# A change to a kernel

A Trainium2 kernel in raw Bass. Each change is traced through the code before it is run; then its result is given, and at the end why.

## The inputs

From the reference program:

~~~python
D_MODEL = 1024
BATCH = 1
SEQ = 1024
DEPTH = 1
RET_HEADS = 8
RET_QK = 64
RET_V = 64
RET_WIDTH = RET_HEADS * RET_V
DIFF_HEADS = 4
DIFF_QK = 64
DIFF_V = 2 * DIFF_QK
DIFF_WIDTH = DIFF_HEADS * DIFF_V
MIX_WIDTH = RET_WIDTH + DIFF_WIDTH
W_RQ = RET_HEADS * RET_QK
W_RK = RET_HEADS * RET_QK
W_RV = RET_WIDTH
W_RG = RET_WIDTH
W_DQ = DIFF_HEADS * 2 * DIFF_QK
W_DK = DIFF_HEADS * 2 * DIFF_QK
W_DV = DIFF_WIDTH
IN_WIDTH = W_RQ + W_RK + W_RV + W_RG + W_DQ + W_DK + W_DV
IN_SPLITS = (W_RQ, W_RQ + W_RK, W_RQ + W_RK + W_RV, W_RQ + W_RK + W_RV + W_RG,
             W_RQ + W_RK + W_RV + W_RG + W_DQ, W_RQ + W_RK + W_RV + W_RG + W_DQ + W_DK)
CHUNK = 128
Q_BLOCK = 128
ROPE_BASE = 10000.0
SUBLN_EPS = 1e-5
LN_EPS = 1e-5
N_EXPERTS = 16
N_GROUPS = 4
EXPERTS_PER_GROUP = N_EXPERTS // N_GROUPS
TOP_K = 2
D_EXPERT = 512
ALPHA = (2 * DEPTH) ** 0.25
BETA = (8 * DEPTH) ** -0.25
N_MOD = 6
kernel_name = 'hybrid_retention_diffattn_moe_deepnorm_adaln'
~~~

The reference program's inputs, by name, type and shape:

~~~text
x: float32 [1, 1024, 1024]
c: float32 [1, 1024]
w_ada: float32 [1, 1024, 6144]
b_ada: float32 [1, 6144]
w_in: float32 [1, 1024, 3584]
w_out: float32 [1, 1024, 1024]
lambda_q1: float32 [1, 64]
lambda_k1: float32 [1, 64]
lambda_q2: float32 [1, 64]
lambda_k2: float32 [1, 64]
diff_subln: float32 [1, 128]
ln_mix_g: float32 [1, 1024]
ln_mix_b: float32 [1, 1024]
ln_ffn_g: float32 [1, 1024]
ln_ffn_b: float32 [1, 1024]
router_w: float32 [1024, 16]
router_b: float32 [16]
w_gate: float32 [1, 16, 1024, 512]
w_up: float32 [1, 16, 1024, 512]
w_down: float32 [1, 16, 512, 1024]
~~~

## The kernel

This version passes the check below. Parts that the changes do not touch are left out, as marked.

~~~python
import math
from contextlib import ExitStack
import concourse.bass as bass
from concourse import mybir
P = 128
D = 1024
S = 1024
NT = S // P
KC = D // P
H = 512
RET_H, DH = 8, 64
PAIRS = RET_H // 2
DIFF_H = 4
NE, NG, EPG = 16, 4, 4
DE = 512
FK = DE // P
MAX_TILES = (2 * S + NE * (P - 1)) // P
IDX_TILES = MAX_TILES + 1
assert IDX_TILES == 1 << 5 and P == 1 << 7
ALPHA = 2.0 ** 0.25
EPS = 1e-5
NEG = -1e30
BIG = 8192.0
LAMBDA_INIT = 0.8 - 0.6 * math.exp(0.0)
CONST_PARTS = [("ident", P), ("causal", P), ("neg_mask", P), ("before", P), ("cos", NT * 32), ("sin", NT * 32),
               ("v_decay", RET_H), ("q_decay", RET_H), ("chunk_decay", PAIRS), ("lower", EPG * EPG), ("steps", NT - 1)]
CONST_AT = {}
# ... lines 28 to 31 left out
CONST_W = _at
RING = 3
RQ, RK, RV, RG, DQ, DK, DV = range(7)
BLOCKS = [("ada", 0), ("ada", 1), ("ada", 2), ("ada", 3), ("in", RQ), ("in", RK), ("ada", 6), ("in", RV), ("ada", 7),
          ("in", RG), ("ada", 8), ("in", DV), ("ada", 9), ("in", DQ), ("ada", 4), ("in", DK), ("ada", 5), ("ada", 10),
          ("ada", 11), ("out", 0), ("out", 1)]
ADA_ORDER = [b for k, b in BLOCKS if k == "ada"]
PROJ_ORDER = [b for k, b in BLOCKS if k == "in"]
def slot_use(kind, b):
    n = BLOCKS.index((kind, b))
    return n % RING, n // RING + 1
def build(nc, x, c, w_ada, b_ada, w_in, w_out, lq1, lk1, lq2, lk2, subln, mix_g, mix_b, ffn_g, ffn_b, router_w,
          router_b, w_gate, w_up, w_down, consts, token_ids, out):
    f32, i32 = mybir.dt.float32, mybir.dt.int32
    ALU, ACT, AX = mybir.AluOpType, mybir.ActivationFunctionType, mybir.AxisListType
    z_rows = nc.dram_tensor("z_rows", (S, D), f32)
    slot_ids = nc.dram_tensor("slot_ids", (IDX_TILES * P, 1), i32)
    y_rows = nc.dram_tensor("y_rows", (MAX_TILES * P, D), f32)
# ... lines 50 to 54 left out
    with ExitStack() as ctx:
        def sb(name, shape, dt=f32):
            return ctx.enter_context(nc.sbuf_tensor(name, shape, dt))
        def sem(name):
            return ctx.enter_context(nc.semaphore(name))
        ring = [sb(f"ring{i}", [P, KC, H]) for i in range(RING)]
        A = sb("region_a", [P, 8192])
        B = sb("region_b", [P, 8192])
        C = sb("region_c", [P, 8192])
        M = sb("region_m", [P, 8192])
        V = sb("region_v", [P, 4096])
# ... lines 66 to 72 left out
        ts_i = sb("ts_i", [1, NE + 1], i32)
        def const(name):
            a, b = CONST_AT[name]
            return cst[:, a:b]
        ident = const("ident")
        cos_t = const("cos").rearrange("p (t a) -> p t a", t=NT)
        sin_t = const("sin").rearrange("p (t a) -> p t a", t=NT)
        hT = A[:].rearrange("p (k s) -> p k s", k=KC)
        probs = A[:, 0:4096].rearrange("p (b c n) -> p b c n", b=2, c=2)
        aT = A[:, 4096:6144].rearrange("p (b n) -> p b n", b=2)
        x1 = A[:].rearrange("p (t d) -> p t d", t=NT)
        xn = B[:].rearrange("p (t d) -> p t d", t=NT)
        rqT = B[:, 0:4096].rearrange("p (c s) -> p c s", c=PAIRS)
        rkT = B[:, 4096:8192].rearrange("p (c s) -> p c s", c=PAIRS)
        dqT, dkT = rqT, rkT
        rk = C[:, 0:4096].rearrange("p (t n) -> p t n", t=NT)
        vs = C[:, 4096:8192].rearrange("p (t n) -> p t n", t=NT)
        g1b = C[:, 0:1024]
        xr = C[:, 1024:3072].rearrange("p (b d) -> p b d", b=2)
        u = C[:, 3072:5120].rearrange("p (b d) -> p b d", b=2)
        z = C[:, 5120:7168].rearrange("p (b d) -> p b d", b=2)
        mixT = C[:, 7168:8192].rearrange("p (k n) -> p k n", k=KC)
        xg = C[:, 0:1024]
        hgT = C[:, 1024:2048].rearrange("p (k n) -> p k n", k=KC)
        sg = C[:, 2048:2560]
        he = C[:, 2560:3072]
        heT = C[:, 3072:3584].rearrange("p (k n) -> p k n", k=FK)
        yb = C[:, 3584:4608]
# ... lines 101 to 118 left out
        def cols(a, n):
            return small[:, a:a + n]
# ... lines 121 to 143 left out
        psum = ctx.enter_context(nc.psum_tensor("psum", [P, 8, H], f32))
        def bank(i):
            return psum[:, i, :]
        def bank2(i):
            return psum[:, i:i + 2, :].rearrange("p b n -> p (b n)")
# ... lines 149 to 163 left out
        hT_dve, proj_done, rot_ready, rotT_done = (
            sem("hT_dve"), sem("proj_done"), sem("rot_ready"), sem("rotT_done"))
        rotT_stored, rs_done, rp_ready, ro_done = (
            sem("rotT_stored"), sem("rs_done"), sem("rp_ready"), sem("ro_done"))
        ro_free, kv_done, state_ready, rvar_ready = (
            sem("ro_free"), sem("kv_done"), sem("state_ready"), sem("rvar_ready"))
# ... lines 170 to 195 left out
        y_out, yg_free, fvar, fstd = (
            sem("y_out"), sem("yg_free"), sem("fvar"), sem("fstd"))
        frstd, fn_ready, ffn_in, dve_step = (
            sem("frstd"), sem("fn_ready"), sem("ffn_in"), sem("dve_step"))
        pool_step = (
            sem("pool_step"))
        av_free = sem("av_free")
        y_zeroed = sem("y_zeroed")
        passed = sem("passed")
        x_in = [sem(f"x_in{i}") for i in range(NT)]
        proj_free = [sem(f"proj_free{i}") for i in range(2)]
        s_done = [sem(f"s_done{i}") for i in range(2)]
        exp_done = [sem(f"exp_done{i}") for i in range(2)]
        xr_in = [sem(f"xr_in{i}") for i in range(2)]
        z_out = [sem(f"z_out{i}") for i in range(2)]
        w_ready = [[sem(f"w_ready{q}{j}") for j in range(3)] for q in range(2)]
        y_in = [[sem(f"y_in{b}{j}") for j in range(2)] for b in range(2)]
        out_done = [sem(f"out_done{i}") for i in range(2)]
        block = ctx.enter_context(nc.Block())
# ... lines 215 to 217 left out
        def bc(ap, shape, at):
            for d in at:
                ap = ap.unsqueeze(d)
            return ap.broadcast_to(shape)
        def wait_nonzero(engine, semaphore, count):
            if count > 0:
                engine.wait_ge(semaphore, count)
        def keys(qb):
            return (qb + 1) * P
        def mod_bank(b):
            return bank(2 if b in (0, 1, 2, 3, 6, 7, 8, 9, 4) else 7)
        def used_up(kind, b):
            if kind == "ada":
                return mod_done, ADA_ORDER.index(b) + 1
            if kind == "in":
                return proj_done, NT * (PROJ_ORDER.index(b) + 1)
            return o_done, NT
        @block.sync
        def _(sp):
            for n, (kind, b) in enumerate(BLOCKS):
                s, _ = slot_use(kind, b)
                if n >= RING:
# ... lines 240 to 242 left out
            def load_expert(e, q):
                gate = w_gate[0][bass.ds(e, 1)].rearrange("o (k p) n -> p (o k) n", p=P)
                up = w_up[0][bass.ds(e, 1)].rearrange("o (k p) n -> p (o k) n", p=P)
                down = w_down[0][bass.ds(e, 1)].rearrange("o (k p) n -> p (o k) n", p=P)
                for j, src in enumerate((gate, up, down)):
                    sp.dma_start(exp_w[q][j], src).then_inc(w_ready[q][j], 16)
            sp.wait_ge(mod_done, len(ADA_ORDER))
            sp.wait_ge(s_done[1], NT * DIFF_H)
            load_expert(0, 0)
            sp.wait_ge(o_done, NT)
# ... lines 253 to 260 left out
        def _(pool):
            pool.dma_start(craw, c.rearrange("o (p k) -> (o p) k", k=KC)).then_inc(small_in, 16)
            pool.dma_start(cst[:], consts).then_inc(consts_in, 16)
            pool.dma_start(b12[:], b_ada[0].rearrange("(b n) -> b n", n=H)).then_inc(small_in, 16)
            for i, v in enumerate((lq1, lk1, lq2, lk2)):
                pool.dma_start(lamv[:, i, :], v[0].partition_broadcast(P)).then_inc(small_in, 16)
            pool.dma_start(subg[:], subln[0].partition_broadcast(P)).then_inc(small_in, 16)
            pool.dma_start(rw[:], router_w.rearrange("(k p) e -> p k e", p=P)).then_inc(small_in, 16)
            pool.dma_start(router_bc[:], router_b.partition_broadcast(P)).then_inc(small_in, 16)
            pool.memset(g2b[:], 0.0).then_inc(pool_step, 1)
            pool.wait_ge(pool_step, 1)
            for g in range(NE, MAX_TILES):
                pool.dma_start(y_rows.ap()[g * P:(g + 1) * P, :], g2b[:]).then_inc(y_zeroed, 16)
            pool.wait_ge(av_done, NT * DIFF_H)
            pool.dma_start(ln_g, mix_g[0].partition_broadcast(P)).then_inc(ln_in, 16)
            pool.dma_start(ln_b, mix_b[0].partition_broadcast(P)).then_inc(ln_in, 16)
            pool.wait_ge(ln_in, 32)
            for t in range(NT):
                pool.wait_ge(un_ready, t + 1)
                pool.tensor_tensor(x1[:, t], u[:, t % 2], ln_g, ALU.mult).then_inc(pool_step, 1)
                pool.wait_ge(pool_step, t + 2)
                pool.tensor_tensor(x1[:, t], x1[:, t], ln_b, ALU.add).then_inc(x1_ready, 1)
            pool.wait_ge(x1_ready, NT)
# ... lines 284 to 311 left out
            def final_affine(t):
                pool.wait_ge(fn_ready, t + 1)
                pool.tensor_tensor(fin[:, t % 2, 0], fin[:, t % 2, 0], ln_g, ALU.mult).then_inc(pool_step, 1)
                pool.wait_ge(pool_step, NT + 2 * t + 2)
                if t >= 2:
                    pool.wait_ge(out_done[t % 2], 16 * (t // 2))
                pool.tensor_tensor(fin[:, t % 2, 1], fin[:, t % 2, 0], ln_b, ALU.add).then_inc(pool_step, 1)
                pool.wait_ge(pool_step, NT + 2 * t + 3)
                pool.dma_start(out_v[:, t], fin[:, t % 2, 1]).then_inc(out_done[t % 2], 16)
# ... lines 321 to 335 left out
        def _(act):
# ... lines 337 to 346 left out
            for t in range(NT):
                act.wait_ge(turned, 2 * t + 1)
                for k in range(4):
                    last = nc.scalar.activation(hT[:, k, t * P:(t + 1) * P], bank((2 * t) % 4)[:, k * P:(k + 1) * P],
                                                ACT.Identity, scale=modcol[:, 1, k:k + 1], bias=modcol[:, 0, k:k + 1])
                last.then_inc(hT_act, 1)
            for i in range(2 * NT):
                t = i % NT
                act.wait_ge(rotT_done, i + 1)
                nc.scalar.activation((rqT, rkT)[i // NT][:, :, t * P:(t + 1) * P],
                                     bank(3 + i % 2).rearrange("p (c n) -> p c n", c=PAIRS), ACT.Copy
                                     ).then_inc(rotT_stored, 1)
            def from_projection(g, dst, func=ACT.Copy, scale=1.0):
                act.wait_ge(proj_done, g + 1)
                nc.scalar.activation(dst, bank(g % 2), func, scale=scale).then_inc(proj_free[g % 2], 1)
            for t in range(NT):
                from_projection(3 * NT + t, ret_out[:, t], ACT.Silu)
            for n in range(NT):
                from_projection(4 * NT + n, dv[:, n])
                act.wait_ge(rvar_ready, n + 1)
                nc.scalar.activation(hstd, hvar, ACT.Sqrt, bias=eps_c, scale=1.0 / DH).then_inc(rstd_ready, 1)
            for b, (dst, scale) in enumerate(((dqT, DH ** -0.5), (dkT, 1.0))):
                for j in range(NT):
                    from_projection((5 + b) * NT + j, dst[:, j // 2, (j % 2) * H:(j % 2 + 1) * H], scale=scale)
            def exps(i):
                for q in range(2):
                    act.wait_ge(max_ready, 2 * i + q + 1)
                    if i >= 2:
                        act.wait_ge(aT_done, i - 1)
                    nc.scalar.activation(probs[:, i % 2, q, 0:keys(i // DIFF_H)], bank2(2 * q)[:, 0:keys(i // DIFF_H)],
                                         ACT.Exp, bias=negmax[:, i % 2, q:q + 1], accum_out=zsum[:, i % 2, q:q + 1]
                                         ).then_inc(exp_done[q], 1)
            exps(0)
            for i in range(NT * DIFF_H):
                if i + 1 < NT * DIFF_H:
                    exps(i + 1)
                act.wait_ge(aT_done, i + 1)
                if i >= 2:
                    act.wait_ge(av_done, i - 1)
                nc.scalar.activation(aT[:, i % 2, 0:keys(i // DIFF_H)], bank2(4)[:, 0:keys(i // DIFF_H)], ACT.Copy
                                     ).then_inc(aT_stored, 1)
            act.wait_ge(ssq_ready, NT)
            nc.scalar.activation(ssq, ssq, ACT.Sqrt, bias=eps_c, scale=1.0 / P).then_inc(rms_std, 1)
            def mixed(t):
                b = t % 2
                if t == 0:
                    for n in range(2):
                        act.dma_start(xr[:, n], x_v[:, n]).then_inc(xr_in[n], 16)
                elif t + 1 < NT:
                    wait_nonzero(act, ovar, t)
                    act.dma_start(xr[:, (t + 1) % 2], x_v[:, t + 1]).then_inc(xr_in[(t + 1) % 2], 16)
                act.wait_ge(mixT_done, t + 1)
                wait_nonzero(act, o_done, t)
                nc.scalar.activation(mixT, bank2(0).rearrange("p (k n) -> p k n", k=KC), ACT.Copy).then_inc(mixT_stored, 1)
                act.wait_ge(ovar, t + 1)
                nc.scalar.activation(l_std[:, b:b + 1], aggr[:, b, 1:2], ACT.Sqrt, bias=eps_c).then_inc(ostd, 1)
                act.wait_ge(orstd, t + 1)
                nc.scalar.activation(u[:, b], u[:, b], ACT.Identity, scale=l_rstd[:, b:b + 1], bias=l_nb[:, b:b + 1]
                                     ).then_inc(un_ready, 1)
            def routed(t):
                b = t % 2
                act.wait_ge(zvar, t + 1)
                nc.scalar.activation(z_std[:, b:b + 1], z_aggr[:, b, 1:2], ACT.Sqrt, bias=eps_c).then_inc(zstd, 1)
                act.wait_ge(zrstd, t + 1)
                if t >= 2:
                    act.wait_ge(z_out[b], 16 * (t // 2))
                    act.wait_ge(zT_done, t - 1)
                nc.scalar.activation(z[:, b], x1[:, t], ACT.Identity, scale=z_rstd[:, b:b + 1], bias=z_nb[:, b:b + 1]
                                     ).then_inc(z_ready, 1)
                act.wait_ge(z_ready, t + 1)
                act.dma_start(z_rows.ap()[t * P:(t + 1) * P, :], z[:, b]).then_inc(z_out[b], 16)
                act.wait_ge(zT_done, t + 1)
                wait_nonzero(act, logits_done, t)
                for k in range(4):
                    last = nc.scalar.activation(h2T[:, k], bank(4)[:, k * P:(k + 1) * P], ACT.Identity,
                                                scale=modcol[:, 3, k:k + 1], bias=modcol[:, 2, k:k + 1])
                last.then_inc(h2_act, 1)
            for t in range(NT + 1):
                if t < NT:
                    mixed(t)
                if t >= 1:
                    routed(t - 1)
            act.wait_ge(lmax_ready, 1)
            nc.scalar.activation(r_exp, r_exp, ACT.Exp).then_inc(lexp_done, 1)
            act.wait_ge(starts_ready, 1)
            total = act.value_load(ts_i[0:1, NE:NE + 1], min_val=NE, max_val=MAX_TILES)
            def modulate_gathered():
                for k in range(KC):
                    last = nc.scalar.activation(hgT[:, k], bank2(2)[:, k * P:(k + 1) * P], ACT.Identity,
                                                scale=modcol[:, 3, k:k + 1], bias=modcol[:, 2, k:k + 1])
                last.then_inc(hg_stored, 1)
            act.sem_inc(silu_done, 1)
# ... lines 439 to 449 left out
            for t in range(NT):
# ... lines 451 to 454 left out
                if t >= 2:
                    act.wait_ge(pool_step, NT + 2 * (t - 2) + 3)
                nc.scalar.activation(fin[:, b, 0], x1[:, t], ACT.Identity, scale=l_rstd[:, b:b + 1],
                                     bias=l_nb[:, b:b + 1]).then_inc(fn_ready, 1)
        @block.vector
        def _(dve):
            steps = [0]
            def link(ins):
                steps[0] += 1
                ins.then_inc(dve_step, 1)
                dve.wait_ge(dve_step, steps[0])
            def mark(ins):
                steps[0] += 1
                ins.then_inc(dve_step, 1)
            def wait_marks():
                dve.wait_ge(dve_step, steps[0])
            def statistics(src, st, ag, ready):
                mark(nc.vector.bn_stats(st[:, 0:6], src[:, 0:H]))
                mark(nc.vector.bn_stats(st[:, 6:12], src[:, H:D]))
                wait_marks()
                nc.vector.bn_aggr(ag, st.rearrange("p (s n) -> p s n", s=2)).then_inc(ready, 1)
            def invert(sd, ag, rs, nb, ready):
                link(nc.vector.reciprocal(rs, sd))
                nc.vector.tensor_scalar(nb, ag[:, 0:1], rs, -1.0, ALU.mult, ALU.mult).then_inc(ready, 1)
# ... lines 479 to 494 left out
            def ada_sum(b):
                s, uses = slot_use("ada", b)
                w = ring[s]
                dve.wait_ge(slot_loaded[s], 16 * uses)
                link(nc.vector.tensor_scalar(w[:, 0, :], w[:, 0, :], cond[:, 0:1], None, ALU.mult))
                for k in range(1, KC):
                    ins = nc.vector.scalar_tensor_tensor(out=w[:, 0, :], in0=w[:, k, :], scalar=cond[:, k:k + 1],
                                                         in1=w[:, 0, :], op0=ALU.mult, op1=ALU.add)
                    if k < KC - 1:
                        link(ins)
                ins.then_inc(ada_summed, 1)
            def mod_store(b):
                dve.wait_ge(mod_done, ADA_ORDER.index(b) + 1)
                vec, half = b // 2, b % 2
                if vec in (2, 5):
                    dst = (g1b if vec == 2 else g2b[:, :])[:, half * H:(half + 1) * H]
                    nc.vector.tensor_copy(dst, mod_bank(b)).then_inc(mod_stored, 1)
                else:
                    at, one = {0: (0, 0.0), 1: (1, 1.0), 3: (2, 0.0), 4: (3, 1.0)}[vec]
                    nc.vector.tensor_scalar(modcol[:, at, half * 4:half * 4 + 4], mod_bank(b)[:, 0:4], one, None,
                                            ALU.add).then_inc(mod_stored, 1)
# ... lines 516 to 535 left out
            for i in range(2 * NT):
                t = i % NT
                dve.wait_ge(proj_done, i + 1)
                v = bank(i % 2).rearrange("p (h a d) -> p h a d", h=RET_H, a=2)
                ta = t1.rearrange("p (h a d) -> p h a d", h=RET_H, a=2)
# ... lines 541 to 545 left out
                mark(nc.vector.tensor_tensor(tb[:, :, 0], v[:, :, 1], sin_b, ALU.mult))
                nc.vector.tensor_tensor(tb[:, :, 1], v[:, :, 0], sin_b, ALU.mult).then_inc(proj_free[i % 2], 1)
                wait_marks()
                dve.wait_ge(proj_free[i % 2], i // 2 + 1)
                if 2 <= i < NT:
                    dve.wait_ge(rotT_done, i - 1)
                dst = (qrot[:, t % 2] if i < NT else rk[:, t]).rearrange("p (h a d) -> p h a d", h=RET_H, a=2)
                mark(nc.vector.tensor_tensor(dst[:, :, 0], ta[:, :, 0], tb[:, :, 0], ALU.subtract))
                nc.vector.tensor_tensor(dst[:, :, 1], ta[:, :, 1], tb[:, :, 1], ALU.add).then_inc(rot_ready, 1)
            ada_sum(6)
            for t in range(NT):
                g = 2 * NT + t
                dve.wait_ge(proj_done, g + 1)
                nc.vector.tensor_tensor(vs[:, t].rearrange("p (h d) -> p h d", h=RET_H),
                                        bank(g % 2).rearrange("p (h d) -> p h d", h=RET_H),
                                        bc(const("v_decay"), [P, RET_H, DH], (2,)), ALU.mult
                                        ).then_inc(proj_free[g % 2], 1)
                if t == 4:
                    mod_store(6)
# ... lines 565 to 569 left out
            for n in range(NT):
                dve.wait_ge(rs_done, n + 1)
                wait_nonzero(dve, ro_done, n)
                mark(nc.vector.tensor_tensor(pm[:, 0], bank(3).rearrange("p (c n) -> p c n", c=PAIRS),
                                             bc(const("causal"), [P, PAIRS, P], (1,)), ALU.mult))
                nc.vector.tensor_tensor(pm[:, 1], bank(4).rearrange("p (c n) -> p c n", c=PAIRS),
                                        bc(const("causal"), [P, PAIRS, P], (1,)), ALU.mult).then_inc(rp_ready, 1)
                if n == 4:
                    mod_store(8)
                dve.wait_ge(ro_done, n + 1)
                o = t1.rearrange("p (c r d) -> p c r d", c=PAIRS, r=2)
                oh = t1.rearrange("p (h d) -> p h d", h=RET_H)
# ... lines 582 to 607 left out
                link(nc.vector.reciprocal(hstd, hstd))
                link(nc.vector.tensor_tensor(xc, xc, bc(hstd, [P, RET_H, DH], (2,)), ALU.mult))
                if n == 0:
                    dve.wait_ge(proj_free[0], 4 * NT // 2)
                    dve.wait_ge(proj_free[1], 4 * NT // 2)
                mark(nc.vector.tensor_tensor(ret_out[:, n], t2, ret_out[:, n], ALU.mult))
            for b in (9, 4, 5, 10):
# ... lines 615 to 618 left out
            def maxima(i):
                for q in range(2):
                    dve.wait_ge(s_done[q], i + 1)
                    nc.vector.tensor_reduce(negmax[:, i % 2, q:q + 1], bank2(2 * q)[:, 0:keys(i // DIFF_H)], AX.X, ALU.max,
                                            negate=True).then_inc(max_ready, 1)
            def combine(i):
                b, qb, h = i % 2, i // DIFF_H, i % DIFF_H
                dve.wait_ge(exp_done[0], i + 1)
                dve.wait_ge(exp_done[1], i + 1)
                link(nc.vector.reciprocal(zinv[:, b], zsum[:, b]))
                mark(nc.vector.tensor_copy(r1[:, qb % 2, h:h + 1], zinv[:, b, 0:1]))
                link(nc.vector.scalar_tensor_tensor(out=zinv[:, b, 1:2], in0=zinv[:, b, 1:2], scalar=zsum[:, b, 0:1],
                                                    in1=nlam, op0=ALU.mult, op1=ALU.mult))
                nc.vector.scalar_tensor_tensor(out=probs[:, b, 0, 0:keys(qb)], in0=probs[:, b, 1, 0:keys(qb)],
                                               scalar=zinv[:, b, 1:2], in1=probs[:, b, 0, 0:keys(qb)],
                                               op0=ALU.mult, op1=ALU.add).then_inc(a_ready, 1)
            def heads_out(qb):
                dve.wait_ge(av_done, DIFF_H * (qb + 1))
                o = dif_out[:, qb].rearrange("p (h e) -> p h e", h=DIFF_H)
                nc.vector.tensor_tensor(o, bank(6).rearrange("p (h e) -> p h e", h=DIFF_H),
                                        bc(r1[:, qb % 2], [P, DIFF_H, P], (2,)), ALU.mult).then_inc(av_free, 1)
                dve.wait_ge(av_free, qb + 1)
                link(nc.vector.tensor_tensor(sqt.rearrange("p (h e) -> p h e", h=DIFF_H), o, o, ALU.mult))
                nc.vector.tensor_reduce(ssq[:, qb * DIFF_H:(qb + 1) * DIFF_H], sqt.rearrange("p (h e) -> p h e", h=DIFF_H),
                                        AX.X, ALU.add).then_inc(ssq_ready, 1)
            maxima(0)
            for i in range(NT * DIFF_H):
                if i + 1 < NT * DIFF_H:
                    maxima(i + 1)
                combine(i)
                if i % DIFF_H == 0 and i > 0:
                    heads_out(i // DIFF_H - 1)
                if i == 5:
                    ada_sum(11)
                if i == 7:
                    mod_store(11)
            heads_out(NT - 1)
            dve.wait_ge(rms_std, 1)
            link(nc.vector.reciprocal(ssq, ssq))
            def mix(t):
                o = dif_out[:, t].rearrange("p (h e) -> p h e", h=DIFF_H)
                link(nc.vector.tensor_tensor(o, o, bc(ssq[:, t * DIFF_H:(t + 1) * DIFF_H], [P, DIFF_H, P], (2,)), ALU.mult))
                nc.vector.tensor_tensor(o, o, bc(subg[:], [P, DIFF_H, P], (1,)), ALU.mult).then_inc(mix_ready, 1)
            def mixed(t):
                b = t % 2
                if t + 1 < NT:
                    mix(t + 1)
                dve.wait_ge(o_done, t + 1)
                nc.vector.tensor_tensor(u[:, b], bank2(2), g1b, ALU.mult).then_inc(o_free, 1)
                dve.wait_ge(o_free, t + 1)
                dve.wait_ge(xr_in[b], 16 * (t // 2 + 1))
                link(nc.vector.scalar_tensor_tensor(out=u[:, b], in0=xr[:, b], scalar=ALPHA, in1=u[:, b],
                                                    op0=ALU.mult, op1=ALU.add))
                statistics(u[:, b], stat[:, b], aggr[:, b], ovar)
                dve.wait_ge(ostd, t + 1)
                invert(l_std[:, b:b + 1], aggr[:, b], l_rstd[:, b:b + 1], l_nb[:, b:b + 1], orstd)
            def routed(t):
                b = t % 2
                dve.wait_ge(x1_ready, t + 1)
                statistics(x1[:, t], z_stat[:, b], z_aggr[:, b], zvar)
                dve.wait_ge(zstd, t + 1)
                invert(z_std[:, b:b + 1], z_aggr[:, b], z_rstd[:, b:b + 1], z_nb[:, b:b + 1], zrstd)
                dve.wait_ge(zT_done, t + 1)
                wait_nonzero(dve, logits_done, t)
                for k in range(4, KC):
                    last = nc.vector.tensor_scalar(h2T[:, k], bank(5)[:, (k - 4) * P:(k - 3) * P],
                                                   modcol[:, 3, k:k + 1], modcol[:, 2, k:k + 1], ALU.mult, ALU.add)
                last.then_inc(h2_dve, 1)
            mix(0)
            for t in range(NT + 1):
                if t < NT:
                    mixed(t)
                if t >= 1:
                    routed(t - 1)
            dve.wait_ge(logits_done, NT)
            dve.wait_ge(z_out[0], 16 * NT // 2)
            dve.wait_ge(z_out[1], 16 * NT // 2)
            te = lambda a: a.rearrange("p (t e) -> p t e", e=NE)
            link(nc.vector.tensor_tensor(te(r_exp), te(bank(7)[:, 0:NT * NE]), bc(router_bc[:], [P, NT, NE], (1,)), ALU.add))
            link(nc.vector.tensor_reduce(r_row, te(r_exp), AX.X, ALU.max))
            nc.vector.tensor_tensor(te(r_exp), te(r_exp), bc(r_row, [P, NT, NE], (2,)), ALU.subtract).then_inc(lmax_ready, 1)
            dve.wait_ge(lexp_done, 1)
            link(nc.vector.tensor_reduce(r_row, te(r_exp), AX.X, ALU.add))
            link(nc.vector.reciprocal(r_row, r_row))
            link(nc.vector.tensor_tensor(te(r_prob), te(r_exp), bc(r_row, [P, NT, NE], (2,)), ALU.mult))
            lower = const("lower").rearrange("p (e j) -> p e j", e=EPG)
            def ranks(values, n, gt, ge, rank):
                v = values.rearrange("p (g e) -> p g e", e=EPG)
                g4 = gt.rearrange("p (g e j) -> p g e j", e=EPG, j=EPG)
                q4 = ge.rearrange("p (g e j) -> p g e j", e=EPG, j=EPG)
                vj, ve = bc(v, [P, n, EPG, EPG], (2,)), bc(v, [P, n, EPG, EPG], (3,))
                mark(nc.vector.tensor_tensor(g4, vj, ve, ALU.is_gt))
                link(nc.vector.tensor_tensor(q4, vj, ve, ALU.is_equal))
                link(nc.vector.tensor_tensor(q4, q4, bc(lower, [P, n, EPG, EPG], (1,)), ALU.mult))
                link(nc.vector.tensor_tensor(g4, g4, q4, ALU.add))
                link(nc.vector.tensor_reduce(rank, g4, AX.X, ALU.add))
# ... lines 715 to 774 left out
            def last_norm(t):
                b = t % 2
                dve.wait_ge(fstd, t + 1)
                invert(l_std[:, b:b + 1], aggr[:, b], l_rstd[:, b:b + 1], l_nb[:, b:b + 1], frstd)
# ... lines 779 to 793 left out
        def _(pe):
            mm, tr = nc.tensor.matmul, nc.tensor.transpose
            def modulation(b):
                m = ADA_ORDER.index(b)
                vec = b // 2
                pe.wait_ge(ada_summed, m + 1)
                if m >= 1:
                    pe.wait_ge(mod_stored, m)
                w, out_b = ring[slot_use("ada", b)[0]], mod_bank(b)
                if vec in (2, 5):
                    mm(out_b, ones[:], w[:, 0, :], start=True, stop=False)
                    last = mm(out_b, ident[0:12, b:b + 1].broadcast_to([12, P]), b12[:, :], start=False, stop=True)
                else:
                    for q in range(4):
                        mm(out_b[:, q:q + 1], w[:, 0, q * P:(q + 1) * P], ones[:, 0:1], start=True, stop=False)
                        last = mm(out_b[:, q:q + 1], b12[:, q * P:(q + 1) * P], ident[0:12, b:b + 1],
                                  start=False, stop=True)
                last.then_inc(mod_done, 1)
# ... lines 812 to 828 left out
            def project(b, j):
# ... lines 830 to 833 left out
                if g >= 2:
                    pe.wait_ge(proj_free[g % 2], g // 2)
                for k in range(KC):
                    if b in (DQ, DK):
                        last = mm(bank(g % 2), ring[s][:, k, (j // 2) * P:(j // 2 + 1) * P],
                                  hT[:, k, (j % 2) * H:(j % 2 + 1) * H], start=(k == 0), stop=(k == KC - 1))
                    else:
                        last = mm(bank(g % 2), hT[:, k, j * P:(j + 1) * P], ring[s][:, k, :],
                                  start=(k == 0), stop=(k == KC - 1))
                last.then_inc(proj_done, 1)
            def turn_rotated(i):
                pe.wait_ge(rot_ready, i + 1)
                if i >= 2:
                    pe.wait_ge(rotT_stored, i - 1)
                src = qrot[:, i % 2] if i < NT else rk[:, i - NT]
                for p in range(PAIRS):
                    last = tr(bank(3 + i % 2)[:, p * P:(p + 1) * P], src[:, p * P:(p + 1) * P], ident)
                last.then_inc(rotT_done, 1)
# ... lines 852 to 866 left out
            for n in range(NT):
                wait_nonzero(pe, rp_ready, n)
                here = slice(n * P, (n + 1) * P)
                for p in range(PAIRS):
                    for r in range(2):
                        rows = slice(r * DH, (r + 1) * DH)
                        last = mm(bank(3 + r)[:, p * P:(p + 1) * P], rkT[rows, p, here], rqT[rows, p, here],
                                  start=True, stop=True)
                last.then_inc(rs_done, 1)
                project(DV, n)
                if n == 3:
                    modulation(8)
                pe.wait_ge(rp_ready, n + 1)
                wait_nonzero(pe, ro_free, n)
                if n >= 1:
                    wait_nonzero(pe, state_ready, n)
                for p in range(PAIRS):
                    for r in range(2):
                        h = 2 * p + r
                        rows = slice(r * DH, (r + 1) * DH)
                        o = bank(5 + r)[:, p * DH:(p + 1) * DH]
                        last = mm(o, pm[:, r, p], vs[:, n, h * DH:(h + 1) * DH], start=True, stop=(n == 0))
                        if n > 0:
                            last = mm(o, rqT[rows, p, here], state[rows, p], start=False, stop=True)
                last.then_inc(ro_done, 1)
                if n < NT - 1:
                    for p in range(PAIRS):
                        last = mm(bank(7)[:, p * P:(p + 1) * P], rk[:, n, p * P:(p + 1) * P], vs[:, n, p * P:(p + 1) * P],
                                  start=True, stop=True)
                    last.then_inc(kv_done, 1)
            for j in range(NT):
                project(DQ, j)
                if j == 3:
                    modulation(9)
            for j in range(NT):
                project(DK, j)
                if j == 3:
                    modulation(4)
            modulation(5)
            modulation(10)
            pe.wait_ge(proj_free[0], 7 * NT // 2)
            pe.wait_ge(proj_free[1], 7 * NT // 2)
            def scores(i):
                qb, h = i // DIFF_H, i % DIFF_H
                for q in range(2):
                    rows = slice(q * DH, (q + 1) * DH)
                    if i >= 1:
                        wait_nonzero(pe, exp_done[q], i)
                    for a in range(0, keys(qb), H):
                        n = min(H, keys(qb) - a)
                        diagonal = a + n == keys(qb)
                        mm(bank(2 * q + a // H)[:, 0:n], dqT[rows, h, qb * P:(qb + 1) * P], dkT[rows, h, a:a + n],
                           start=True, stop=not diagonal)
                    mm(bank(2 * q + a // H)[:, n - P:n], ident, const("neg_mask"), start=False, stop=True
                       ).then_inc(s_done[q], 1)
            scores(0)
            for i in range(NT * DIFF_H):
                qb, h = i // DIFF_H, i % DIFF_H
                if i + 1 < NT * DIFF_H:
                    scores(i + 1)
                if i == 6:
                    modulation(11)
                pe.wait_ge(a_ready, i + 1)
                wait_nonzero(pe, aT_stored, i)
                for kb in range(qb + 1):
                    last = tr(bank2(4)[:, kb * P:(kb + 1) * P], probs[:, i % 2, 0, kb * P:(kb + 1) * P], ident)
                last.then_inc(aT_done, 1)
                pe.wait_ge(aT_stored, i + 1)
                if h == 0:
                    wait_nonzero(pe, av_free, qb)
                for kb in range(qb + 1):
                    last = mm(bank(6)[:, h * P:(h + 1) * P], aT[:, i % 2, kb * P:(kb + 1) * P],
                              dv[:, kb, h * P:(h + 1) * P], start=(kb == 0), stop=(kb == qb))
                last.then_inc(av_done, 1)
            def mixed(t):
                pe.wait_ge(mix_ready, t + 1)
                wait_nonzero(pe, mixT_stored, t)
                for k in range(KC):
                    src = ret_out if k < 4 else dif_out
                    last = tr(bank(k // 4)[:, (k % 4) * P:(k % 4 + 1) * P], src[:, t, (k % 4) * P:(k % 4 + 1) * P], ident)
                last.then_inc(mixT_done, 1)
                pe.wait_ge(mixT_stored, t + 1)
                wait_nonzero(pe, o_free, t)
                for half in range(2):
                    s, uses = slot_use("out", half)
                    if t == 0:
                        pe.wait_ge(slot_loaded[s], 16 * uses)
                    for k in range(KC):
                        last = mm(bank(2 + half), mixT[:, k], ring[s][:, k, :], start=(k == 0), stop=(k == KC - 1))
                last.then_inc(o_done, 1)
            def routed(t):
                pe.wait_ge(z_ready, t + 1)
                wait_nonzero(pe, h2_act, t)
                wait_nonzero(pe, h2_dve, t)
                for k in range(KC):
                    last = tr(bank(4 + k // 4)[:, (k % 4) * P:(k % 4 + 1) * P], z[:, t % 2, k * P:(k + 1) * P], ident)
                last.then_inc(zT_done, 1)
                pe.wait_ge(h2_act, t + 1)
                pe.wait_ge(h2_dve, t + 1)
                for k in range(KC):
                    last = mm(bank(7)[:, t * NE:(t + 1) * NE], h2T[:, k], rw[:, k], start=(k == 0), stop=(k == KC - 1))
                last.then_inc(logits_done, 1)
            pe.wait_ge(exp_done[0], NT * DIFF_H)
            pe.wait_ge(exp_done[1], NT * DIFF_H)
            pe.wait_ge(mod_stored, len(ADA_ORDER))
            for t in range(NT + 1):
                if t < NT:
                    mixed(t)
                if t >= 1:
                    routed(t - 1)
            pe.wait_ge(mask_ready, 1)
            mm(bank(0)[:, 0:NT * NE], const("before"), r_mask, start=True, stop=True)
            mm(bank(1)[:, 0:NT * NE], ones[:], r_mask, start=True, stop=True).then_inc(count_done, 1)
            def turn_gathered(done):
                pe.wait_ge(gathered, done * 16 + 16)
                pe.wait_ge(hg_stored, done)
                for k in range(KC):
                    last = tr(bank2(2)[:, k * P:(k + 1) * P], xg[:, k * P:(k + 1) * P], ident)
                last.then_inc(xgT_done, 1)
            pe.wait_ge(slots_ready, 1)
# ... lines 987 to 991 left out
            with pe.Fori(0, NE // 2) as i:
                for q in range(2):
# ... lines 994 to 999 left out
                    with pe.Fori(first, end) as g:
                        pe.wait_ge(hg_stored, g + 1)
                        pe.wait_ge(silu_done, g + 1)
                        for k in range(KC):
                            last = mm(bank(0), hgT[:, k], w_g[:, k, :], start=(k == 0), stop=(k == KC - 1))
                        last.then_inc(gate_done, 1)
                        pe.wait_ge(he_ready, g + 1)
                        for k in range(KC):
                            last = mm(bank(1), hgT[:, k], w_u[:, k, :], start=(k == 0), stop=(k == KC - 1))
                        last.then_inc(up_done, 1)
                        turn_gathered(g + 1)
                        pe.wait_ge(he_ready, g + 2)
                        pe.wait_ge(heT_stored, g + 1)
                        for k in range(FK):
                            last = tr(bank(4)[:, k * P:(k + 1) * P], he[:, k * P:(k + 1) * P], ident)
                        last.then_inc(heT_done, 1)
                        pe.wait_ge(heT_stored, g + 2)
# ... lines 1017 to 1022 left out
def table_of_constants():
# ... lines 1024 to 1030 left out
    parts = {
# ... lines 1032 to 1040 left out
        "lower": np.tile((np.arange(EPG)[None, :] < np.arange(EPG)[:, None]).reshape(1, -1), (P, 1)),
        "steps": np.tile(P * np.arange(1, NT)[None, :], (P, 1)),
    }
    return np.ascontiguousarray(np.concatenate([np.asarray(parts[n], np.float32) for n, _ in CONST_PARTS], axis=1))
_INS = ["x", "c", "w_ada", "b_ada", "w_in", "w_out", "lambda_q1", "lambda_k1", "lambda_q2", "lambda_k2", "diff_subln",
        "ln_mix_g", "ln_mix_b", "ln_ffn_g", "ln_ffn_b", "router_w", "router_b", "w_gate", "w_up", "w_down"]
def kernel(**inputs):
# ... lines 1048 to 1054 left out
    for name in _INS + ["consts", "token_ids"]:
        a = np.ascontiguousarray(inputs[name] if name in inputs else tables[name])
        arrays[f"in_{name}"] = a
        args.append(nc.dram_tensor(f"in_{name}", a.shape, mybir.dt.from_np(a.dtype), kind="ExternalInput").ap())
    out = nc.dram_tensor("out", (1, S, D), mybir.dt.float32, kind="ExternalOutput").ap()
# ... lines 1060 to 1063 left out
~~~

## The check

Each version is built for the chip and then run in the instruction-level simulator with its race detector on. The run must end, and the outputs must be finite and agree with the reference within bounds. A version can fail by a data race, a semaphore race, a deadlock, NaN or inf, wrong values, a read of memory that it has not written, or a refusal by the build. The simulator fills memory that was never written with NaN and refuses most reads of bytes that still belong to an earlier tile.

## Change 1, to the kernel above

~~~diff
--- before.py
+++ after.py
@@ -84,10 +84,11 @@
         xn = B[:].rearrange("p (t d) -> p t d", t=NT)
         rqT = B[:, 0:4096].rearrange("p (c s) -> p c s", c=PAIRS)
         rkT = B[:, 4096:8192].rearrange("p (c s) -> p c s", c=PAIRS)
-        dqT, dkT = rqT, rkT
+        dkT = rkT
         rk = C[:, 0:4096].rearrange("p (t n) -> p t n", t=NT)
         vs = C[:, 4096:8192].rearrange("p (t n) -> p t n", t=NT)
         g1b = C[:, 0:1024]
+        dqT = [rqT, C[:, 1024:5120].rearrange("p (c s) -> p c s", c=DIFF_H)]
         xr = C[:, 1024:3072].rearrange("p (b d) -> p b d", b=2)
         u = C[:, 3072:5120].rearrange("p (b d) -> p b d", b=2)
         z = C[:, 5120:7168].rearrange("p (b d) -> p b d", b=2)
@@ -202,6 +203,7 @@
         av_free = sem("av_free")
         y_zeroed = sem("y_zeroed")
         passed = sem("passed")
+        dq_zeroed = sem("dq_zeroed")
         x_in = [sem(f"x_in{i}") for i in range(NT)]
         proj_free = [sem(f"proj_free{i}") for i in range(2)]
         s_done = [sem(f"s_done{i}") for i in range(2)]
@@ -271,6 +273,10 @@
             pool.wait_ge(pool_step, 1)
             for g in range(NE, MAX_TILES):
                 pool.dma_start(y_rows.ap()[g * P:(g + 1) * P, :], g2b[:]).then_inc(y_zeroed, 16)
+            pool.wait_ge(rs_done, NT)
+            pool.wait_ge(ro_done, NT)
+            pool.memset(dqT[0][DH:P], 0.0).then_inc(dq_zeroed, 1)
+            pool.memset(dqT[1][0:DH], 0.0).then_inc(dq_zeroed, 1)
             pool.wait_ge(av_done, NT * DIFF_H)
             pool.dma_start(ln_g, mix_g[0].partition_broadcast(P)).then_inc(ln_in, 16)
             pool.dma_start(ln_b, mix_b[0].partition_broadcast(P)).then_inc(ln_in, 16)
@@ -365,9 +371,16 @@
                 from_projection(4 * NT + n, dv[:, n])
                 act.wait_ge(rvar_ready, n + 1)
                 nc.scalar.activation(hstd, hvar, ACT.Sqrt, bias=eps_c, scale=1.0 / DH).then_inc(rstd_ready, 1)
-            for b, (dst, scale) in enumerate(((dqT, DH ** -0.5), (dkT, 1.0))):
-                for j in range(NT):
-                    from_projection((5 + b) * NT + j, dst[:, j // 2, (j % 2) * H:(j % 2 + 1) * H], scale=scale)
+            for j in range(NT):
+                g = 5 * NT + j
+                act.wait_ge(proj_done, g + 1)
+                for q in range(2):
+                    rows = slice(q * DH, (q + 1) * DH)
+                    last = nc.scalar.activation(dqT[q][rows, j // 2, (j % 2) * H:(j % 2 + 1) * H], bank(g % 2)[rows, :],
+                                                ACT.Copy, scale=DH ** -0.5)
+                last.then_inc(proj_free[g % 2], 1)
+            for j in range(NT):
+                from_projection(6 * NT + j, dkT[:, j // 2, (j % 2) * H:(j % 2 + 1) * H])
             def exps(i):
                 for q in range(2):
                     act.wait_ge(max_ready, 2 * i + q + 1)
@@ -376,15 +389,18 @@
                     nc.scalar.activation(probs[:, i % 2, q, 0:keys(i // DIFF_H)], bank2(2 * q)[:, 0:keys(i // DIFF_H)],
                                          ACT.Exp, bias=negmax[:, i % 2, q:q + 1], accum_out=zsum[:, i % 2, q:q + 1]
                                          ).then_inc(exp_done[q], 1)
-            exps(0)
-            for i in range(NT * DIFF_H):
-                if i + 1 < NT * DIFF_H:
-                    exps(i + 1)
+            def store_turned(i):
                 act.wait_ge(aT_done, i + 1)
                 if i >= 2:
                     act.wait_ge(av_done, i - 1)
                 nc.scalar.activation(aT[:, i % 2, 0:keys(i // DIFF_H)], bank2(4)[:, 0:keys(i // DIFF_H)], ACT.Copy
                                      ).then_inc(aT_stored, 1)
+            for i in range(NT * DIFF_H):
+                if i >= 2:
+                    store_turned(i - 2)
+                exps(i)
+            store_turned(NT * DIFF_H - 2)
+            store_turned(NT * DIFF_H - 1)
             act.wait_ge(ssq_ready, NT)
             nc.scalar.activation(ssq, ssq, ACT.Sqrt, bias=eps_c, scale=1.0 / P).then_inc(rms_std, 1)
             def mixed(t):
@@ -403,7 +419,7 @@
                 act.wait_ge(orstd, t + 1)
                 nc.scalar.activation(u[:, b], u[:, b], ACT.Identity, scale=l_rstd[:, b:b + 1], bias=l_nb[:, b:b + 1]
                                      ).then_inc(un_ready, 1)
-            def routed(t):
+            def renormed(t):
                 b = t % 2
                 act.wait_ge(zvar, t + 1)
                 nc.scalar.activation(z_std[:, b:b + 1], z_aggr[:, b, 1:2], ACT.Sqrt, bias=eps_c).then_inc(zstd, 1)
@@ -415,17 +431,20 @@
                                      ).then_inc(z_ready, 1)
                 act.wait_ge(z_ready, t + 1)
                 act.dma_start(z_rows.ap()[t * P:(t + 1) * P, :], z[:, b]).then_inc(z_out[b], 16)
+            def modulated(t):
                 act.wait_ge(zT_done, t + 1)
                 wait_nonzero(act, logits_done, t)
                 for k in range(4):
                     last = nc.scalar.activation(h2T[:, k], bank(4)[:, k * P:(k + 1) * P], ACT.Identity,
                                                 scale=modcol[:, 3, k:k + 1], bias=modcol[:, 2, k:k + 1])
                 last.then_inc(h2_act, 1)
-            for t in range(NT + 1):
+            for t in range(NT + 2):
                 if t < NT:
                     mixed(t)
-                if t >= 1:
-                    routed(t - 1)
+                if 1 <= t <= NT:
+                    renormed(t - 1)
+                if t >= 2:
+                    modulated(t - 2)
             act.wait_ge(lmax_ready, 1)
             nc.scalar.activation(r_exp, r_exp, ACT.Exp).then_inc(lexp_done, 1)
             act.wait_ge(starts_ready, 1)
@@ -643,11 +662,11 @@
                                         AX.X, ALU.add).then_inc(ssq_ready, 1)
             maxima(0)
             for i in range(NT * DIFF_H):
+                if i % DIFF_H == 1 and i > 1:
+                    heads_out(i // DIFF_H - 1)
+                combine(i)
                 if i + 1 < NT * DIFF_H:
                     maxima(i + 1)
-                combine(i)
-                if i % DIFF_H == 0 and i > 0:
-                    heads_out(i // DIFF_H - 1)
                 if i == 5:
                     ada_sum(11)
                 if i == 7:
@@ -672,12 +691,13 @@
                 statistics(u[:, b], stat[:, b], aggr[:, b], ovar)
                 dve.wait_ge(ostd, t + 1)
                 invert(l_std[:, b:b + 1], aggr[:, b], l_rstd[:, b:b + 1], l_nb[:, b:b + 1], orstd)
-            def routed(t):
+            def renormed(t):
                 b = t % 2
                 dve.wait_ge(x1_ready, t + 1)
                 statistics(x1[:, t], z_stat[:, b], z_aggr[:, b], zvar)
                 dve.wait_ge(zstd, t + 1)
                 invert(z_std[:, b:b + 1], z_aggr[:, b], z_rstd[:, b:b + 1], z_nb[:, b:b + 1], zrstd)
+            def modulated(t):
                 dve.wait_ge(zT_done, t + 1)
                 wait_nonzero(dve, logits_done, t)
                 for k in range(4, KC):
@@ -685,11 +705,13 @@
                                                    modcol[:, 3, k:k + 1], modcol[:, 2, k:k + 1], ALU.mult, ALU.add)
                 last.then_inc(h2_dve, 1)
             mix(0)
-            for t in range(NT + 1):
+            for t in range(NT + 2):
                 if t < NT:
                     mixed(t)
-                if t >= 1:
-                    routed(t - 1)
+                if 1 <= t <= NT:
+                    renormed(t - 1)
+                if t >= 2:
+                    modulated(t - 2)
             dve.wait_ge(logits_done, NT)
             dve.wait_ge(z_out[0], 16 * NT // 2)
             dve.wait_ge(z_out[1], 16 * NT // 2)
@@ -906,31 +928,26 @@
             modulation(10)
             pe.wait_ge(proj_free[0], 7 * NT // 2)
             pe.wait_ge(proj_free[1], 7 * NT // 2)
-            def scores(i):
+            pe.wait_ge(dq_zeroed, 2)
+            def scores(i, q):
                 qb, h = i // DIFF_H, i % DIFF_H
-                for q in range(2):
-                    rows = slice(q * DH, (q + 1) * DH)
-                    if i >= 1:
-                        wait_nonzero(pe, exp_done[q], i)
-                    for a in range(0, keys(qb), H):
-                        n = min(H, keys(qb) - a)
-                        diagonal = a + n == keys(qb)
-                        mm(bank(2 * q + a // H)[:, 0:n], dqT[rows, h, qb * P:(qb + 1) * P], dkT[rows, h, a:a + n],
-                           start=True, stop=not diagonal)
-                    mm(bank(2 * q + a // H)[:, n - P:n], ident, const("neg_mask"), start=False, stop=True
-                       ).then_inc(s_done[q], 1)
-            scores(0)
-            for i in range(NT * DIFF_H):
-                qb, h = i // DIFF_H, i % DIFF_H
-                if i + 1 < NT * DIFF_H:
-                    scores(i + 1)
-                if i == 6:
-                    modulation(11)
+                wait_nonzero(pe, exp_done[q], i)
+                for a in range(0, keys(qb), H):
+                    n = min(H, keys(qb) - a)
+                    diagonal = a + n == keys(qb)
+                    mm(bank(2 * q + a // H)[:, 0:n], dqT[q][:, h, qb * P:(qb + 1) * P], dkT[:, h, a:a + n],
+                       start=True, stop=not diagonal)
+                mm(bank(2 * q + a // H)[:, n - P:n], ident, const("neg_mask"), start=False, stop=True
+                   ).then_inc(s_done[q], 1)
+            def turn_probs(i):
+                qb = i // DIFF_H
                 pe.wait_ge(a_ready, i + 1)
                 wait_nonzero(pe, aT_stored, i)
                 for kb in range(qb + 1):
                     last = tr(bank2(4)[:, kb * P:(kb + 1) * P], probs[:, i % 2, 0, kb * P:(kb + 1) * P], ident)
                 last.then_inc(aT_done, 1)
+            def times_v(i):
+                qb, h = i // DIFF_H, i % DIFF_H
                 pe.wait_ge(aT_stored, i + 1)
                 if h == 0:
                     wait_nonzero(pe, av_free, qb)
@@ -938,6 +955,17 @@
                     last = mm(bank(6)[:, h * P:(h + 1) * P], aT[:, i % 2, kb * P:(kb + 1) * P],
                               dv[:, kb, h * P:(h + 1) * P], start=(kb == 0), stop=(kb == qb))
                 last.then_inc(av_done, 1)
+            for i in range(NT * DIFF_H + 2):
+                if i >= 2:
+                    turn_probs(i - 2)
+                if i < NT * DIFF_H:
+                    scores(i, 0)
+                if i >= 2:
+                    times_v(i - 2)
+                if i < NT * DIFF_H:
+                    scores(i, 1)
+                if i == 7:
+                    modulation(11)
             def mixed(t):
                 pe.wait_ge(mix_ready, t + 1)
                 wait_nonzero(pe, mixT_stored, t)
@@ -969,11 +997,11 @@
             pe.wait_ge(exp_done[0], NT * DIFF_H)
             pe.wait_ge(exp_done[1], NT * DIFF_H)
             pe.wait_ge(mod_stored, len(ADA_ORDER))
-            for t in range(NT + 1):
+            for t in range(NT + 2):
                 if t < NT:
                     mixed(t)
-                if t >= 1:
-                    routed(t - 1)
+                if t >= 2:
+                    routed(t - 2)
             pe.wait_ge(mask_ready, 1)
             mm(bank(0)[:, 0:NT * NE], const("before"), r_mask, start=True, stop=True)
             mm(bank(1)[:, 0:NT * NE], ones[:], r_mask, start=True, stop=True).then_inc(count_done, 1)
~~~

### Trace

**Step 1. Hunks in order.**
- Views: `dkT = rkT`. `dqT` becomes a list: `rqT` (B 0:4096) and C 1024:5120.
- New semaphore `dq_zeroed`.
- Pool: waits on `rs_done` and `ro_done`, then memsets `dqT[0][DH:P]` and `dqT[1][0:DH]`.
- ACT: each DQ projection is stored by two half-partition activations with one `proj_free` increment; DK is stored separately.
- ACT attention: `store_turned(i - 2)`, then `exps(i)`.
- ACT tail: `routed` is split into `renormed` and `modulated`, over NT+2 trips.
- DVE: `heads_out` moves to `i % 4 == 1`, `combine` goes before `maxima(i + 1)`, and the tail is split the same way.
- PE: wait `dq_zeroed` 2; scores contract 128 rows; the loop becomes `turn_probs`, `scores(.,0)`, `times_v`, `scores(.,1)`; `modulation(11)` moves to i=7; `routed` lags by two.

**Step 2. Do the memsets hit live bytes?** B rows 64:128 of 0:4096 are `rqT`, read by the `rs_done` and `ro_done` matmuls. C 1024:5120 overlaps `rk` (0:4096) and the first quarter of `vs` (4096:5120). `rk` is last read by the kv matmuls at n=6, and `vs` by the output matmuls at n=7. Pool waits `ro_done` 8, whose eighth increment comes from a later PE matmul than all of these. The Trainium skill's TensorE page states that matmuls start and complete in program order, so 8 covers the kv reads too. The DVE writes of `rk` and `vs` precede those PE reads. `g1b` is C 0:1024, which is disjoint. The wait on `ro_done` closes this.

**Step 3. Who writes every byte of dqT before scores?** ACT at g=40..47 writes rows 0:64 of `dqT[0]` and rows 64:128 of `dqT[1]`; j//2 gives heads 0..3 and j%2 the two 512-column halves, so all 4×1024 columns are filled. Pool fills the other rows. ACT's first write follows `proj_done` 41, produced after PE finished retention. ACT and Pool rows are disjoint. PE waits `dq_zeroed` 2 (exactly two increments) and `proj_free` 28 each: 56 projections over two parities give 28. The first half activation carries no increment, but ACT is strict FIFO and `last` follows it. Every new access starts at partition 0 or 64, and the Pool operands are SBUF. No NaN byte remains.

**Step 4. Is the product the same?** `dqT[0]` has q=0 in rows 0:64 and zero below; `dkT` is finite throughout rows 0:128. The sum over 128 rows therefore equals the old 64-row sum. The mask matmul still uses `start=False` on columns n-P:n. Values hold.

**Step 5. Does the larger dqT collide with later users?** `xr` (C 1024:3072) is loaded by ACT in `mixed(0)`, after `ssq_ready` 8. That needs `heads_out(7)`, thus `av_done` 32, later on PE than all scores. `u` is written after `o_done`. SP's expert load waits `s_done[1]` 32; `scores(31,1)` is now the last score, so both halves are finished. Scratch placed by left-out lines cannot be judged.

**Step 6. Attention, first trips. Deadlock?** PE i=0: both scores without waits. DVE `maxima(0)`, ACT `exps(0)`, DVE `combine(0)`. PE i=1 needs `exp_done` 1. DVE `maxima(1)` follows, then ACT `exps(1)`. PE i=2: `turn_probs(0)` needs `a_ready` 1; `scores(2,0)` needs `exp_done[0]` 2; `times_v(0)` needs `aT_stored` 1, which ACT gives at its i=2 before `exps(2)`; then `scores(2,1)`. DVE i=1 does `combine(1)`, then `maxima(2)`, which needs both. No producer stands behind its own consumer.

**Step 7. Block boundary, i=4..6.** Could `heads_out(0)` at DVE i=5 form a cycle? It waits `av_done` 4, from `times_v(3)` at PE i=5. That needs `aT_stored` 4, from ACT i=5 after `exps(4)`, and `scores(5,0)` needs `exp_done[0]` 5. DVE had finished `combine(4)` and `maxima(5)`; the latter needs `scores(5,1)`, after `times_v(3)`. Then `times_v(4)` at PE i=6 needs `av_free` 1, given by `heads_out(0)`. Before it, `scores(6,0)` needs `exp_done[0]` 6, from `exps(5)`, whose maxima are done. Acyclic, and bank 6 is protected by `av_free`. Last: `heads_out(6)` at i=29, `heads_out(7)` after the loop; PE i=33 runs `times_v(31)`, and ACT stores 30 and 31 after its loop.

**Step 8. Double buffers.** `exps(i)` waits `aT_done` i-1, so `turn_probs(i-2)` has read `probs[i%2]`; through `a_ready`, `combine(i-2)` has read `zsum`. `maxima(i)` writes `negmax[i%2]` after `combine(i-1)` waited `exp_done` i, which covers `exps(i-2)`. `store_turned(i)` waits `av_done` i-1, covering `aT[i%2]`. `turn_probs(i)` waits `aT_stored` i before rewriting banks 4 and 5. Scores wait `exp_done[q]` i, which also implies the DVE maximum was read. `r1[qb%2]` written by `combine(4qb)` has the other parity from `heads_out(qb-1)`, and later links cover its mark.

**Step 9. Modulation 11.** DVE does `ada_sum(11)` at i=5 after `maxima(6)`; PE needs it after `scores(7,1)`. DVE i=7 runs `maxima(8)` before `mod_store(11)`; that maximum needs PE i=8, which follows `modulation(11)` and does not wait for its store. `maxima(7)` at DVE i=6 needs only `scores(7,.)`, ahead of the modulation. Bank 7 is apart from banks 0–6. No cycle.

**Step 10. Tail.** At step 2, PE runs `mixed(2)`, `routed(0)`; ACT and DVE run `mixed(2)`, `renormed(1)`, `modulated(0)`. `routed(0)` transposes after `z_ready` 1 (step 1), then waits for h2 halves from `modulated(0)`, which itself waits only for `zT_done` 1. Step 3: `renormed(2)` waits `zT_done` 1 and `z_out[0]` 16, both already on their way, before rewriting `z[0]`. `modulated(1)` waits `logits_done` 1 from `routed(0)`. At steps 8 and 9 PE runs `routed(6)` and `routed(7)`; ACT and DVE run `modulated(6)` and `modulated(7)`, with `renormed(7)` at step 8. All counts reach 8.

**Step 11. Does the split lose a guard on u?** DVE `mixed(t)` rewrites `u[t%2]`, read by Pool at t-2. `renormed(t-2)` at step t-1 waits `x1_ready` t-1, so the guard remains. The `z_*` statistics live only in `renormed`. Banks 4 and 5 are rewritten after `h2_act` and `h2_dve` t; `h2T` is rewritten after `logits_done` t.

**Step 12. Weighing.** No fault follows from the printed lines. The riskiest new access is the Pool memset over `rk` and `vs` in C, closed by `pool.wait_ge(ro_done, NT)`; its reader is closed by `pe.wait_ge(dq_zeroed, 2)`. The forecast is a pass, with residual risk in left-out scratch placement.

Verdict before the run: it passes the check (chance of passing: 88 in 100).

### Result

The version passed the check.

## Why change 1 passed

A near version deadlocked:

~~~text
DeadlockException: Deadlock detected!
simulate(): machine quiescent with 28 timeline(s) still parked — deadlock:
  core 0 I-206: parked on SemWait { wait: SyncWait { sync_type: semaphore, id: 146, ant_name: Some("un_ready"), wait_mode: sem_ge_imm, wait_value: Some(3), wait_reg: None }, receive_overhead_ns: 35 }
  core 0 I-2448: parked on SemWait { wait: SyncWait { sync_type: semaphore, id: 152, ant_name: Some("zT_done"), wait_mode: sem_ge_imm, wait_value: Some(1), wait_reg: None }, receive_overhead_ns: 7 }
[cut]
~~~

From that version to this one:

~~~diff
--- before.py
+++ after.py
@@ -420,5 +420,5 @@
                 nc.scalar.activation(u[:, b], u[:, b], ACT.Identity, scale=l_rstd[:, b:b + 1], bias=l_nb[:, b:b + 1]
                                      ).then_inc(un_ready, 1)
-            def routed(t):
+            def renormed(t):
                 b = t % 2
                 act.wait_ge(zvar, t + 1)
@@ -432,4 +432,5 @@
                 act.wait_ge(z_ready, t + 1)
                 act.dma_start(z_rows.ap()[t * P:(t + 1) * P, :], z[:, b]).then_inc(z_out[b], 16)
+            def modulated(t):
                 act.wait_ge(zT_done, t + 1)
                 wait_nonzero(act, logits_done, t)
@@ -438,9 +439,11 @@
                                                 scale=modcol[:, 3, k:k + 1], bias=modcol[:, 2, k:k + 1])
                 last.then_inc(h2_act, 1)
-            for t in range(NT + 1):
+            for t in range(NT + 2):
                 if t < NT:
                     mixed(t)
-                if t >= 1:
-                    routed(t - 1)
+                if 1 <= t <= NT:
+                    renormed(t - 1)
+                if t >= 2:
+                    modulated(t - 2)
             act.wait_ge(lmax_ready, 1)
             nc.scalar.activation(r_exp, r_exp, ACT.Exp).then_inc(lexp_done, 1)
@@ -689,5 +692,5 @@
                 dve.wait_ge(ostd, t + 1)
                 invert(l_std[:, b:b + 1], aggr[:, b], l_rstd[:, b:b + 1], l_nb[:, b:b + 1], orstd)
-            def routed(t):
+            def renormed(t):
                 b = t % 2
                 dve.wait_ge(x1_ready, t + 1)
@@ -695,4 +698,5 @@
                 dve.wait_ge(zstd, t + 1)
                 invert(z_std[:, b:b + 1], z_aggr[:, b], z_rstd[:, b:b + 1], z_nb[:, b:b + 1], zrstd)
+            def modulated(t):
                 dve.wait_ge(zT_done, t + 1)
                 wait_nonzero(dve, logits_done, t)
@@ -702,9 +706,11 @@
                 last.then_inc(h2_dve, 1)
             mix(0)
-            for t in range(NT + 1):
+            for t in range(NT + 2):
                 if t < NT:
                     mixed(t)
-                if t >= 1:
-                    routed(t - 1)
+                if 1 <= t <= NT:
+                    renormed(t - 1)
+                if t >= 2:
+                    modulated(t - 2)
             dve.wait_ge(logits_done, NT)
             dve.wait_ge(z_out[0], 16 * NT // 2)
~~~

The easiest place to break is the lag of two on PE. In trip 2, PE runs `mixed(2)` before `routed(0)`. Inside `mixed(2)`, `pe.wait_ge(mixT_stored, t + 1)` needs 3, and that comes from ACT's `mixed(2)`.

In the near version, ACT's trip 1 ends in `routed(0)`, whose `act.wait_ge(zT_done, t + 1)` needs 1. Only PE's `routed(0)` gives that, and it stands behind the `mixed(2)` on PE. So PE waits for ACT and ACT for PE. The message fits: one instruction is parked on `zT_done` 1, likely on ACT or DVE since it names no engine. Another is parked on `un_ready` 3, which ACT's `mixed(2)` would give; that is likely Pool at t=2.

This version leaves only `renormed(0)` in ACT's trip 1 and moves that wait into `modulated(0)`, under `if t >= 2:` and after `mixed(2)`. PE then gets `mixT_stored` 3, finishes `mixed(2)`, and gives `zT_done` 1.

DVE is split the same way. By count, its old order alone would not close this cycle: `mix(2)` gives `mix_ready` 3 and `o_free` 2 is given before its `routed(0)` (not run). The deciding rule is in the code: each engine's in-order stream and its semaphore counts.

The trace in hindsight. The forecast was right. Step 10 decided it: it places `renormed(1)` and `modulated(0)` after `mixed(2)`, and the counts hold. It is thin there, because it never names the `mixT_stored` 3 that PE's `mixed(2)` needs from ACT before `routed(0)`, which is the edge the near version turned into a cycle. Step 12 put the greatest risk in the Pool memset instead; its guards, `pool.wait_ge(ro_done, NT)` and `pe.wait_ge(dq_zeroed, 2)`, do hold on recount. Steps 5 and 12 left scratch placement open because lines are left out; the pass settles that for the check, not for a chip.

To carry over. When one engine's stage is delayed by a trip in a semaphore pipeline, check that every wait on that stage's result in the other engines' streams comes after the work the delayed engine needs first, here ACT's `mixed(2)` before its wait for `zT_done` 1.
